# A change to a kernel

A Trainium2 kernel in raw Bass. Each change is traced through the code before it is run; then its result is given, and at the end why.

## The inputs

From the reference program:

~~~python
D_MODEL = 2048
BATCH = 1
SEQ = 256
DEPTH = 1
CTX_LEN = 256
GRID_W = 64
EPS = 1e-6
N_MOD = 6
CONV_DIM = 2048
CONV_WIDTH = 31
DN_HEADS = 16
DN_DK = 128
DN_DV = 128
DN_QK = DN_HEADS * DN_DK
DN_V = DN_HEADS * DN_DV
SHORT_CONV = 5
CHUNK = 64
PEER_HEADS = 8
PEER_KEYS = 128
PEER_EXPERTS = PEER_KEYS * PEER_KEYS
PEER_QDIM = 256
PEER_HALF = PEER_QDIM // 2
PEER_TOPK = 16
PEER_BLOCK = 128
COL_GLU = 2 * CONV_DIM
COL_QKV = 2 * DN_QK + DN_V
COL_Z = DN_V
COL_AB = 4 * DN_HEADS
COL_BR = 2 * D_MODEL
IN_COLS = COL_GLU + COL_QKV + COL_Z + COL_AB + COL_BR
BRANCH_WIDTH = 1024
N_BRANCH = 3
A_HEADS = 8
A_KEY = 128
A_VAL = BRANCH_WIDTH // A_HEADS
A_FDIM = A_HEADS * A_KEY
A_CHUNK = 64
B_HEADS = 8
B_HDIM = BRANCH_WIDTH // B_HEADS
B_CONV = 4
B_C = 8.0
C_HDIM = 64
C_HEADS = BRANCH_WIDTH // C_HDIM
C_GROUPS = 2
C_STATE = 128
C_CONV = 4
C_CHUNK = 128
C_CONV_DIM = BRANCH_WIDTH + 2 * C_GROUPS * C_STATE
IN_COLS_2 = sum(SPLITS)
_first_inputs = second_inputs
def setup_inputs(seed=0):
    out = dict(first_inputs(seed))
    for name, value in second_inputs(seed + 1).items():
        if name != "x":
            out[name + "_2"] = value
    return out
def setup_inputs(seed=0):
    import zlib
    import numpy as np
    out = dict(_drawn_inputs(seed))
    spreads = {}
    factors = {'conv_b': 3.73,
     'conv_ln_g': 2.973,
     'conv_ln_b': 5.666,
     'dn_norm_g': 3.004,
     'ssd_d_2': 28.961}
    for name, (base, spread) in spreads.items():
        noise = np.random.default_rng([zlib.crc32(name.encode()), seed]).standard_normal(out[name].shape)
        drawn = base * np.exp(spread * noise) if base else spread * noise
        out[name] = jnp.asarray(drawn.astype(out[name].dtype))
    for name, factor in factors.items():
        out[name] = (out[name] * factor).astype(out[name].dtype)
    return out
~~~

## The kernel

This version passes the check below. Parts that the changes do not touch are left out, as marked.

~~~python
import concourse.bass as bass
from concourse import mybir
from contextlib import ExitStack
P = 128
D = 2048
KT = D // P
L = 256
EPS = 1e-6
SLOTS = 4
HEADS = 16
SHORT = 5
WIDTH = 31
ROWW = 64
# ... lines 14 to 31 left out
def flat(ap):
    return ap.rearrange("p s c -> p (s c)")
# ... lines 34 to 37 left out
        sem = lambda name: ctx.enter_context(nc.semaphore(name))
        at = -(-nc.sbuf_base // 32) * 32
# ... lines 40 to 43 left out
        self.cols = sb("cols", [P, NCOLS])
# ... lines 45 to 57 left out
        self.gsum, self.kdec, self.etot, self.negegc = (tables[:, m, :] for m in range(4))
# ... lines 59 to 65 left out
        self.inverse_out, self.rows_out, self.spilled = sem("inverse_blocks_out"), sem("decay_rows_out"), sem("spilled")
# ... lines 67 to 71 left out
    def sem(self, stage, name):
        if stage not in self.stage_sems:
            taken = self.stage_sems[stage] = []
            def finish():
                self.nc.clear_and_free_semaphores(taken)
                self.nc.all_engine_barrier()
            stage.callback(finish)
        self.stage_sems[stage].append(self.nc.alloc_semaphore(name))
        return self.stage_sems[stage][-1]
    def t(self, slot, n):
        return self.arena[:, slot:slot + n, :]
# ... lines 83 to 183 left out
def split(k, name, src, hi, lo, slots=KT, saves=0):
# ... lines 185 to 222 left out
        src = following3 if following is None else following
# ... lines 224 to 228 left out
        sem = k.raw_loaded[r] if following is None else k.slot_loaded[r]
# ... lines 230 to 295 left out
def prologue(k, first_weights):
    nc = k.nc
    CH = 512
# ... lines 299 to 301 left out
        sem = lambda n: k.sem(stage, n)
        cols_in, chunk_in = sem("cols_in"), [sem(f"mod_chunk_in{i}") for i in range(8)]
        silu_done, step, kept, turned, out_done = (sem(f"mod_{s}") for s in ("silu", "step", "kept", "turned", "out"))
        rows_of = lambda at: flat(k.t(160, 16)[:, at, :])[0:2, :]
        both = k.silu_c[:].rearrange("p (b t) -> p t b", b=2)
# ... lines 307 to 376 left out
def rms_norm(k, name, src, dst, tmp, n, parts, wait_tokens=False):
    nc = k.nc
    with ExitStack() as stage:
        sem = lambda s: k.sem(stage, f"{name}_{s}")
        squared, added, root, inverse, scaled, written = (sem(s) for s in (
            "squared", "added", "root", "inverse", "scaled", "written"))
# ... lines 383 to 416 left out
def grid_conv_side(k):
    out = {}
    CH = 512
    PIECES = 8
    first = 2 * D // CH * 4
# ... lines 422 to 446 left out
        src = k.t(64, 16).rearrange("p s (r w) -> p s r w", w=ROWW)
        dst = k.t(144, 16).rearrange("p s (r w) -> p s r w", w=ROWW)
# ... lines 449 to 490 left out
        at = COL_AT["b_mod"][0] + 32
# ... lines 492 to 497 left out
def channel_norm(k, name, tile, tiles, per_sum, n, scale, bias, tmp0, before=None, after=None, beside=None):
# ... lines 499 to 501 left out
    bank = (lambda r: k.ps[r]) if per_sum == 1 else (lambda r: k.ps[0])
    nafter = 2 if after is not None else 1
    with ExitStack() as stage:
        sem = lambda s: k.sem(stage, f"{name}_{s}")
        activated, squared, summed, root, inverse, scaled = (sem(s) for s in (
            "activated", "squared", "summed", "root", "inverse", "scaled"))
# ... lines 508 to 548 left out
def short_conv(k, dve, step, freed, pairs, tmp):
    taps = [SHORT // 2] + [q for q in range(SHORT) if q != SHORT // 2]
    bufs = len(tmp)
    for p, pair in enumerate(pairs):
        for n, q in enumerate(taps):
            for b, (slot, width, w0, j) in enumerate(pair):
# ... lines 555 to 559 left out
                if n == 0:
                    if 2 * p + b >= bufs:
                        dve.wait_ge(freed, 2 * p + b - bufs + 1)
                    ins = dve.tensor_scalar(o, x, w, None, ALU.mult)
                else:
# ... lines 565 to 567 left out
                    ins = dve.scalar_tensor_tensor(out=o[:, :, a:z], in0=x[:, :, a + s:z + s], scalar=w,
# ... lines 569 to 575 left out
def query_stage(k, w, hi, lo, w_next):
# ... lines 577 to 584 left out
    with ExitStack() as stage:
        sem = lambda n: k.sem(stage, f"query_{n}")
# ... lines 587 to 659 left out
        def _(dve):
# ... lines 661 to 665 left out
            done = 0
# ... lines 667 to 679 left out
def conv_stage(k, w, following3, scratch):
# ... lines 681 to 692 left out
    rows, norm_rows = k.t(28, 1)[:, 0, 0:P], k.t(28, 1)[:, 0, P:2 * P]
    with ExitStack() as stage:
        sem = lambda n: k.sem(stage, f"conv_{n}")
        tile_ready, tile_kept, ln_root, ln_scaled_first, ln_scaled, ln_done, step, kept = (sem(n) for n in (
            "tile_ready", "tile_kept", "ln_root", "ln_inverse", "ln_scaled", "ln_done", "step", "kept"))
        wab_in, tri_in, product, a_step, v_step, turned, cums, sign_set, rows_turned, rows_kept = (sem(n) for n in (
# ... lines 699 to 706 left out
        def _(sp):
# ... lines 708 to 723 left out
            for j in range(2, 9):
                load(j)
                if j == 8:
                    sp.wait_ge(rows_kept, 1)
                    for c in range(4):
                        for d in range(2):
                            at = 32 * c + 16 * d
                            dst = bass.AP(scratch["g"].tensor, (4 * d + c) * P, [[8 * P, HEADS], [1, P]])
# ... lines 732 to 761 left out
        def _(pe):
            def sums(first, last):
                for n in range(first, last):
                    pe.wait_ge(sq_done, n + 1)
                    wide = 4 if n < HEADS else 2
# ... lines 767 to 823 left out
        def _(act):
# ... lines 825 to 827 left out
            def keep(n):
                p, b = n // 2, n % 2
                slot, width, _w0, j = pairs[p][b]
                act.wait_ge(step, 10 * p + 9 + b)
                act.activation(k.t(slot + width * j, width), k.t(tmp[n % 4], width), ACT.Silu).then_inc(kept, 1)
# ... lines 833 to 872 left out
            act.activation(k.kdec, k.kdec, ACT.Exp).then_inc(a_step, 1)
            act.activation(k.etot, k.etot, ACT.Exp).then_inc(a_step, 1)
            act.activation(k.negegc, k.gsum, ACT.Exp).then_inc(a_step, 1)
            act.wait_ge(rows_turned, 1)
            act.copy(rows, k.ps[5][:, 256:256 + P]).then_inc(rows_kept, 1)
# ... lines 878 to 905 left out
        def _(dve):
# ... lines 907 to 934 left out
            dve.wait_ge(turned, 1)
# ... lines 936 to 941 left out
            dve.tensor_tensor(k.kdec, k.etot, k.gsum, ALU.subtract).then_inc(v_step, 1)
            dve.wait_ge(v_step, 8)
            kd = k.kdec.rearrange("p (c r) -> p c r", c=4)
# ... lines 945 to 947 left out
            dve.tensor_scalar(k.negegc, k.negegc, -1.0, None, ALU.mult).then_inc(v_step, 1)
# ... lines 949 to 961 left out
CHUNKS = 4
# ... lines 963 to 965 left out
ORDER = ((2, 3, 0, 1), (3, 2, 1, 0))
def matrix_of(dram, h):
# ... lines 968 to 973 stand in the diff
    tiles = w.shape[0]
    four_d = lambda slot: flat(k.t(slot, 4)).rearrange("p (d c t) -> p d c t", c=4, d=2)
# ... lines 976 to 979 left out
    turned = flat(k.t(184, 4))
    prod = k.t(188, 1)[:, 0, :]
# ... lines 982 to 987 stand in the diff
    percol = lambda ap, h, c, d: ap[:, 32 * c + 16 * d + h:32 * c + 16 * d + h + 1]
# ... lines 989 to 993 left out
    with ExitStack() as stage:
        sem = lambda n: k.sem(stage, f"prep_{n}")
        sem2 = lambda n: [sem(f"{n}{b}") for b in range(2)]
        mask_in, diff_done, relu_done, e_done, eg_done, kk_ready, n_done, attn_done, qg_done, masked, zeroed = (
            sem(n) for n in ("mask_in", "diff_done", "relu_done", "decay_done", "row_exp_done", "kk_ready",
# ... lines 999 to 1004 stand in the diff
            sp.wait_ge(k.rows_out, 16 * 8)
            def rows_in(h):
# ... lines 1007 to 1009 left out
                src = bass.AP(scratch["g"].tensor, h * ROW_GAP, [[0, P], [1, ROW_GAP]])
                sp.dma_start(grow[h % 2].rearrange("p d c t -> p (d c t)"), src).then_inc(grow_in[h % 2], 16)
            def blocks_in(n):
                b, d = n // 2, n % 2
                for m in range(2):
                    sp.wait_ge(m_out[m], 16 * 4 * (b + 1))
                if n >= 2:
                    sp.wait_ge(k.inverse_out, 32 * (n - 1))
                for c in range(CHUNKS):
                    sp.dma_start(blk[n % 2][32 * c:32 * c + 32].rearrange("p (i j) -> p i j", j=32),
                                 blocks_of(scratch["m"], b, d, c)).then_inc(blk_in[n % 2], 16)
            def inverse_out(n):
                sp.wait_ge(sub_done, n + 1)
                for m, src in enumerate((blk[n % 2], turned)):
                    dst = bass.AP(scratch["inv"].tensor, (4 * m + n) * P * 1024, [[1024, P], [1, 1024]])
                    sp.dma_start(dst, src).then_inc(k.inverse_out, 16)
# ... lines 1026 to 1028 left out
            for j in range(tiles):
                for i in (2 * j - 5, 2 * j - 4):
# ... lines 1031 to 1033 left out
                    for h in at_half(i, 4):
                        sp.wait_ge(n_done, h + 1)
                        sp.dma_start(matrix_of(scratch["m"], h), m_[h % 2].rearrange("p d c t -> p (d c t)")
                                     ).then_inc(m_out[h % 2], 16)
                    for h in at_half(i, 6):
                        sp.wait_ge(masked, h + 1)
                        sp.wait_ge(qg_done, h + 1)
                        sp.dma_start(scratch["aq"][h], aq[h % 2]).then_inc(aq_out[h % 2], 16)
# ... lines 1042 to 1044 left out
                for n in range(4):
                    if j == (17, 17, 36, 41)[n]:
# ... lines 1047 to 1052 stand in the diff
        def _(pe):
            def products(h):
# ... lines 1055 to 1058 left out
                if h >= 2:
                    pe.wait_ge(attn_done, h - 1)
# ... lines 1061 to 1079 left out
        def _(act):
# ... lines 1081 to 1085 left out
            def evacuate(j):
# ... lines 1087 to 1089 left out
                if j == 32:
                    for b in range(2):
                        act.wait_ge(m_out[b], 16 * HEADS // 2)
# ... lines 1093 to 1099 left out
            def row_exp(h):
# ... lines 1101 to 1105 left out
                act.activation(wide(qg[h % 2]), wide(grow[h % 2][:, :, 0:2]), ACT.Exp).then_inc(eg_done, 1)
# ... lines 1107 to 1110 left out
            def differences(h, d):
                act.wait_ge(grow_in[h % 2], 16 * (h // 2 + 1))
                act.wait_ge(attn_done, h - 1)
                act.wait_ge(n_done, h - 1)
                for c in range(CHUNKS):
                    ins = act.activation(e[h % 2][:, d, c, :], grow[h % 2][:, d, c, :], ACT.Relu,
                                         bias=percol(k.gsum, h, c, d), scale=-1.0)
                if d == 1:
                    ins.then_inc(relu_done, 1)
            def decays(h, d):
                act.wait_ge(relu_done, h + 1)
                for c in range(CHUNKS):
                    ins = act.activation(e[h % 2][:, d, c, :], e[h % 2][:, d, c, :], ACT.Exp,
                                         bias=lnbeta(h, c, d), scale=-1.0)
                if d == 1:
                    ins.then_inc(e_done, 1)
# ... lines 1127 to 1147 left out
        def _(pool):
            def clear(n):
                pool.wait_ge(blk_in[n % 2], 64 * (n // 2 + 1))
                x = blk[n % 2]
                for half in (16, 8, 4, 2, 1):
                    pairs = 16 // half
                    rows, cols = (half, 0) if n % 2 == 0 else (0, half)
                    at = bass.AP(x.tensor, x.offset + rows * 32 + cols,
                                 [list(x.ap[0]), [66 * half, pairs], [32, half], [1, half]])
                    pool.memset(at, 0.0)
                diag = bass.AP(x.tensor, x.offset, [list(x.ap[0]), [33, 32]])
                pool.memset(diag, 1.0).then_inc(zeroed, 1)
            for n in range(4):
                clear(n)
                if n == 1:
                    for b in range(2):
                        pool.wait_ge(m_out[b], 16 * 8)
# ... lines 1165 to 1170 stand in the diff
                dve.wait_ge(k.hi_done, 2 * (s + j) + q + 1)
                dve.tensor_tensor(k.staged(1, q), k.raw(j % 2)[:, q * 1024:(q + 1) * 1024], k.staged(0, q),
                                  ALU.subtract).then_inc(k.lo_done, 1)
            def differences(h):
                dve.wait_ge(grow_in[h % 2], 16 * (h // 2 + 1))
                if h >= 2:
                    dve.wait_ge(attn_done, h - 1)
                for d in range(2):
                    ins = dve.tensor_tensor(e[h % 2][:, d], gsum4[:, :, d, h:h + 1].broadcast_to([P, CHUNKS, P]),
                                            grow[h % 2][:, d], ALU.subtract)
                ins.then_inc(diff_done, 1)
            def matrices(h):
                dve.wait_ge(e_done, h + 1)
                dve.wait_ge(kk_ready, h + 1)
                if h >= 2:
                    dve.wait_ge(m_out[h % 2], 16 * (h // 2))
                kk = k.ps[4 + h % 2][:].unsqueeze(1).broadcast_to([P, 2, 512])
                dve.scalar_tensor_tensor(out=wide(m_[h % 2]), in0=kk, scalar=-1.0, in1=wide(e[h % 2]), op0=ALU.mult,
                                         op1=ALU.mult).then_inc(n_done, 1)
            def attention(h):
# ... lines 1191 to 1193 left out
                dve.tensor_tensor(wide(attn[h % 2]), qk, wide(e[h % 2][:, :, 0:2]), ALU.mult).then_inc(attn_done, 1)
                dve.tensor_tensor(wide(qg[h % 2]), wide(qg[h % 2]), q, ALU.mult).then_inc(qg_done, 1)
            def causal(h):
                if h == 0:
                    dve.wait_ge(mask_in, 16)
                dve.wait_ge(attn_done, h + 1)
                dve.tensor_tensor(attn[h % 2], attn[h % 2], incl, ALU.mult).then_inc(masked, 1)
            steps = [0]
            def substitute():
                for n in range(4):
                    v = blk[n % 2].rearrange("p (i j) -> p i j", j=32)
                    dve.wait_ge(zeroed, n + 1)
                    for i in range(30):
                        t = 30 - i if n % 2 == 0 else 1 + i
                        r, c = (slice(0, t), slice(t + 1, 32)) if n % 2 == 0 else (slice(t + 1, 32), slice(0, t))
# ... lines 1209 to 1221 left out
                    if n > 0:
                        dve.wait_ge(k.inverse_out, 32 * n)
# ... lines 1224 to 1251 left out
def delta_scan(k, y_slot, gate_slot, z_slot, hi_slot, lo_slot, scratch):
    nc = k.nc
    four = lambda ap: ap.rearrange("p (c t) -> p c t", t=P)
    both = lambda ap: ap.rearrange("p (d c t) -> p d c t", d=2, t=P)
    flat4 = lambda ap: ap.rearrange("p c t -> p (c t)")
    at = lambda slot, n: flat(k.t(slot, n))
    mat = both(at(16, 4))
    invt = [both(at(20 + 4 * b, 4)) for b in range(2)]
    ksc = [both(at(28 + 4 * b, 4)) for b in range(2)]
    kneg, wt = both(at(36, 4)), both(at(40, 4))
# ... lines 1262 to 1267 stand in the diff
    attn, qg = ([a[:, 512 * m:512 * m + 512].rearrange("p (d c t) -> p d c t", c=2, d=2) for a in aq] for m in range(2))
    pair = at(192, 2).rearrange("p (m d t) -> p m d t", m=2, d=2)
    state, vn = ([pair[:, m, d, :] for d in range(2)] for m in range(2))
    key = lambda h: four(flat(k.t(80 + 2 * h, 2)))
    bank = lambda b: four(k.ps[b][:])
    S, O = (0, 1), (2, 3)
    o = lambda h: k.t(lo_slot + h, 1)[:, 0, :]
    square, root = k.t(194, 1)[:, 0, :], k.t(195, 1)[:, 0, :]
    W0, W1, X5, T0, T1, Y5, Z5, X6, N, Z6 = range(10)
    sums = lambda h: k.ps[4 + (USES * (h + 1) + (N if h + 1 < HEADS else W0)) % 4][:, 0:L]
# ... lines 1278 to 1283 stand in the diff
    quarter = lambda b: slice(32 * b, 32 * b + 32)
    LOW, HIGH = slice(0, 64), slice(64, 128)
    with ExitStack() as stage:
        sem = lambda n: k.sem(stage, f"dn_{n}")
        sem2 = lambda n: [sem(f"{n}{d}") for d in range(2)]
        zeroed, mat_in, y_in = (sem(n) for n in ("invt_zeroed", "matrix_in", "y_in"))
        v_in, aq_in, plain_in, turned_in = (sem2(n) for n in ("v_in", "attn_in", "inverse_in", "inverse_turned_in"))
        n5_set, n6_set, d5_set, r5_set, d6_set, r6_set, invt_set = (sem(n) for n in (
            "n5_set", "n6_set", "d5_set", "r5_set", "d6_set", "r6_set", "invt_set"))
        tr_ready, ksc_done, kneg_done, vtok_done, w_ready, o_ready, o_kept, gated = (sem(n) for n in (
            "turned", "k_scaled", "k_negated", "v_kept", "w_ready", "o_ready", "o_kept", "gated"))
# ... lines 1295 to 1297 left out
        x5_ready, x5_kept, y5_ready, y5_kept, z5_ready, x6_ready, x6_kept, z6_ready = (sem(n) for n in (
            "x5_ready", "x5_kept", "y5_ready", "y5_kept", "z5_ready", "x6_ready", "x6_kept", "z6_ready"))
        z5_kept, z6_kept, w_kept = (sem2(n) for n in ("z5_kept", "z6_kept", "w_kept"))
        new_ready, vn_done, snew_ready, s_done = (sem2(n) for n in ("new_ready", "vn_done", "snew_ready", "s_done"))
        block = stage.enter_context(nc.Block())
# ... lines 1303 to 1320 stand in the diff
                sp.dma_start(flat4(vst[n % 2]), scratch["v"][:, 2 * n:2 * n + 2].rearrange("p s c -> p (s c)")).then_inc(v_in[n % 2], 16)
            def attention_in(n):
                if n >= 2:
# ... lines 1324 to 1331 stand in the diff
            matrix_in(1)
            values_in(1)
            for n in range(1, HEADS):
                if n + 1 < HEADS:
                    if n + 1 == 8:
                        sp.wait_ge(k.inverse_out, 32 * 4)
                    inverses_in(n + 1)
                    matrix_in(n + 1)
                    values_in(n + 1)
                attention_in(n)
                if n == 1:
# ... lines 1343 to 1366 stand in the diff
                    for d in range(2):
                        pool.wait_ge(new_ready[d], 4 * (n - 1))
                    pool.wait_ge(w_ready, n - 1)
# ... lines 1370 to 1384 stand in the diff
                pe.wait_ge(v_in[n % 2], 16 * (n // 2 + 1))
                if n >= 1:
# ... lines 1387 to 1389 left out
                for c in range(CHUNKS):
                    pe.transpose(ahead(n, T0)[:, c, :], key(n)[:, c, :], k.ident[:])
                for c in range(CHUNKS):
                    mm = pe.transpose(ahead(n, T1)[:, c, :], vst[n % 2][:, c, :], k.ident[:])
                mm.then_inc(tr_ready, 1)
            def level(out, lhs, rhs, ready):
                for c in range(CHUNKS):
# ... lines 1397 to 1411 stand in the diff
                level(ahead(n, Y5), r5, x5, y5_ready)
            def z5_(n):
# ... lines 1414 to 1427 stand in the diff
                    pe.wait_ge(z5_kept[d], n + 1)
# ... lines 1429 to 1434 stand in the diff
                                       stop=True)
                mm.then_inc(w_ready, 1)
# ... lines 1437 to 1442 stand in the diff
                    for d in range(2):
                        pe.wait_ge(w_kept[d], h + 1)
# ... lines 1445 to 1448 left out
                for d in range(2):
# ... lines 1450 to 1452 left out
                    mm = pe.matmul(bank(S[d])[:, 1, :], invt[h % 2][:, d, c, :], vtok[h % 2][:, c, :], start=True,
                                   stop=(s == 0))
                    if s > 0:
                        mm = pe.matmul(bank(S[d])[:, 1, :], wt[:, d, c, :], state[d], start=False, stop=True)
                    mm.then_inc(new_ready[d], 1)
                if s >= 2:
                    for d in range(2):
                        c = ORDER[d][s]
                        mm = pe.matmul(bank(O[c])[:, 0, :], state[d], qg[h % 2][:, d, c, :], start=(s == 2), stop=False)
                        if s == 2:
                            mm.then_inc(o_ready2[d], 1)
            def old(h, s):
                for d in range(2):
                    c = ORDER[d][s]
                    pe.wait_ge(vn_done[d], 4 * h + s + 1)
                    if s < 3:
                        pe.matmul(bank(S[d])[:, 2, :], ksc[h % 2][:, d, c, :], vn[d], start=True,
                                  stop=True).then_inc(snew_ready[d], 1)
                if s >= 2:
                    for d in range(2):
                        c = ORDER[d][s]
                        mm = pe.matmul(bank(O[c])[:, 0, :], vn[d], attn[h % 2][:, d, c, :], start=False, stop=(s == 3))
                    if s == 3:
                        mm.then_inc(o_ready, 1)
            def norm_sums(h):
                pe.wait_ge(squared, h + 1)
                if h + 2 < HEADS:
                    pe.wait_ge(vtok_done, h + 3)
                if h == HEADS - 1:
# ... lines 1482 to 1489 stand in the diff
            for h in range(HEADS):
                after = h + 1 < HEADS
# ... lines 1492 to 1500 left out
                if after:
                    y5_(h + 1)
# ... lines 1503 to 1516 left out
        def _(act):
            def vnew(h, s):
                for d in range(2):
                    act.wait_ge(new_ready[d], 4 * h + s + 1)
                    act.copy(vn[d], bank(S[d])[:, 1, :]).then_inc(vn_done[d], 1)
            def values(n):
                act.wait_ge(tr_ready, n + 1)
                if n >= 2:
                    for d in range(2):
                        act.wait_ge(new_ready[d], 4 * (n - 1))
                act.copy(vtok[n % 2], ahead(n, T1)).then_inc(vtok_done, 1)
            def x5_out(n):
                act.wait_ge(x5_ready, n + 1)
                if n >= 1:
                    act.wait_ge(z5_ready, n)
                act.copy(x5, ahead(n, X5)).then_inc(x5_kept, 1)
            def x6_out(n):
                act.wait_ge(x6_ready, n + 1)
                if n >= 1:
                    act.wait_ge(z6_ready, n)
                act.copy(x6, ahead(n, X6)).then_inc(x6_kept, 1)
# ... lines 1538 to 1544 stand in the diff
                act.copy(r6[quarter(2), :, quarter(3)], z[quarter(2), :, quarter(3)]).then_inc(z5_kept[0], 1)
            def z6_out(n):
                act.wait_ge(z6_ready, n + 1)
                act.copy(invt[n % 2][LOW, 0, :, HIGH], ahead(n, Z6)[LOW, :, HIGH]).then_inc(z6_kept[0], 1)
# ... lines 1549 to 1557 left out
                act.activation(root, sums(h), ACT.Sqrt, bias=k.eps[:, 0:1], scale=1.0 / P).then_inc(rooted, 1)
            def high(h):
# ... lines 1560 to 1568 stand in the diff
                vnew(h, 0)
                if h > 0:
# ... lines 1571 to 1574 left out
                if n < HEADS:
                    values(n)
# ... lines 1577 to 1592 left out
        def _(dve):
            def scaled(n, dst, table, done):
                dve.wait_ge(tr_ready, n + 1)
                for d in range(2):
# ... lines 1597 to 1610 stand in the diff
                dve.tensor_copy(r6[quarter(1), :, quarter(0)], z[quarter(1), :, quarter(0)]).then_inc(z5_kept[1], 1)
            def z6_out(n):
                dve.wait_ge(z6_ready, n + 1)
                dve.tensor_copy(invt[n % 2][HIGH, 1, :, LOW], ahead(n, Z6)[HIGH, :, LOW]).then_inc(z6_kept[1], 1)
            def w_kept_(h):
                dve.wait_ge(w_ready, h + 1)
                for d in range(2):
                    src = side(h, W0 + d)
                    if d == 1:
                        ins = dve.tensor_copy(wt[:, d, 0:3, :], src[:, 0:3, :])
                    else:
                        dve.tensor_copy(wt[:, d, 3, :], src[:, 3, :])
                        ins = dve.tensor_copy(wt[:, d, 0:2, :], src[:, 0:2, :])
                    ins.then_inc(w_kept[d], 1)
            def new_state(h, s):
                for d in range(2):
                    c = ORDER[d][s]
                    dve.wait_ge(snew_ready[d], 3 * h + s + 1)
                    if s == 0:
                        dve.tensor_copy(state[d], bank(S[d])[:, 2, :]).then_inc(s_done[d], 1)
                    else:
# ... lines 1632 to 1634 left out
                        dve.scalar_tensor_tensor(out=state[d], in0=state[d], scalar=percol(k.etot, h, c, d),
                                                 in1=bank(S[d])[:, 2, :], op0=ALU.mult, op1=ALU.add).then_inc(s_done[d], 1)
            def outputs(h):
                dve.wait_ge(o_ready, h + 1)
                for c in range(2):
                    dve.tensor_copy(o(h)[:, c * P:(c + 1) * P], bank(O[c])[:, 0, :]).then_inc(o_kept, 1)
# ... lines 1641 to 1651 left out
            def low(h):
                dve.wait_ge(o_high, h + 1)
                dve.tensor_tensor(k.r(lo_slot + h, 1)[:, 0, :], o(h), k.r(hi_slot + h, 1)[:, 0, :],
# ... lines 1655 to 1665 stand in the diff
                new_state(h, 0)
                if h > 1:
# ... lines 1668 to 1670 left out
                if n < HEADS:
                    scaled(n, ksc[n % 2], k.kdec, ksc_done)
                new_state(h, 1)
                if n < HEADS:
                    y5_out(n)
                    scaled(n, kneg, k.negegc, kneg_done)
# ... lines 1677 to 1705 left out
def output_stage(k, weights, o_hi, o_lo, br_slot, y_slot, x_slot, following3, x_saved):
# ... lines 1707 to 1714 left out
    with ExitStack() as stage:
        sem = lambda n: k.sem(stage, f"outs_{n}")
        x_in, gated, merged, m_high, m_low, x_done, squared, spread, summed, root, inverted, row_ready, scaled, t_high, t_low = (
# ... lines 1718 to 1863 left out
def expert_input(k, u, hi, lo, q_slot, key_slot, score_slot, w_slot, acts_dram, v):
# ... lines 1865 to 1880 left out
    with ExitStack() as stage:
        sem = lambda n: k.sem(stage, f"peer_{n}")
        scored, copied, step, tail, exp_done, turned, columns, hots, placed, hots_read, kept = (sem(n) for n in (
# ... lines 1884 to 1887 left out
        def _(sp):
# ... lines 1889 to 1892 left out
            def spill(t0, g, r, buffer):
                sp.wait_ge(k.tile_out, g * SLOTS + (e0 + t0 + r + 1))
                dst = acts_dram[t0 + r] if isinstance(g, int) else acts_dram[
# ... lines 1896 to 1921 left out
        def _(pe):
# ... lines 1923 to 1954 left out
            def plain(t0, g):
# ... lines 1956 to 2186 left out
        added, weighted, a_high, a_low, x_in, kept, kept2, turned = (k.sem(stage, f"expert_{n}") for n in (
            "added", "acts_weighted", "acts_high", "acts_low", "x_in", "tokens0_kept", "tokens1_kept", "turned"))
# ... lines 2189 to 2191 left out
        both, ones_gains = k.norm_cols[:, 0:16], k.norm_cols[:, 16:48].rearrange("p (m c) -> p m c", c=2)
        total = lambda m: k.t(sum_slot + m, 1)[:, 0, :]
        scaled = lambda m: k.t(scaled_slot + m, 1)[:, 0, :]
# ... lines 2195 to 2360 left out
    wide = lambda slot, c: flat(k.t(slot + 4 * c, 4))
    tile = lambda slot, j: k.t(slot + j, 1)[:, 0, :]
    fs, t1s, keys, sums = F_AT, 148, 132, 140
    one = tile(172, 0)
# ... lines 2365 to 2402 left out
        sem = lambda n: k.sem(stage, f"mix_{n}")
# ... lines 2404 to 2410 left out
        masks_in, turned, vtok_done, diff_done, e_done, qk_done, scored, masked, summed, off_ready, off_done, o_ready, o_done = (
            sem(n) for n in ("masks_in", "turned", "vtok_done", "diff_done", "e_done", "qk_done", "scored", "masked",
                             "summed", "off_ready", "off_done", "o_ready", "o_done"))
# ... lines 2414 to 2420 left out
        n_act, n_dve, row_set, scaled, h_high, h_low, wdt_in, wdt_high, wdt_low, dt_ready, final_done, x_out = (sem(n) for n in (
            "norm_act", "norm_dve", "row_set", "norm_scaled", "h_high", "h_low", "wdt_in", "wdt_high", "wdt_low", "dt_ready",
            "final_done", "x_out"))
# ... lines 2424 to 3119 left out
        sem = lambda n: k.sem(stage, f"final_{n}")
        x_in, gated, added, squared, prescaled, summed, root, inverted, row_ready, scaled, stored = (sem(n) for n in (
            "x_in", "gated", "added", "squared", "prescaled", "summed", "root", "inverted", "row_ready",
            "scaled", "stored"))
# ... lines 3124 to 3243 left out
        scratch = {n: nc.dram_tensor(f"delta_{n}", shape, F32).ap() for n, shape in (
            ("v", (P, 32, L)), ("y", (P, KT, L)), ("g", (P, P)), ("norm", (96, P)), ("m", (HEADS * HEAD_GAP,)), ("aq", (HEADS, P, 1024)),
            ("inv", (2 * HEADS * 32 * 1024,)))}
        def keep(slot, count, func=ACT.Copy):
# ... lines 3248 to 3311 left out
    cols = {
        "c": a["c"], "c_ctx": a["c_ctx"], "norm1_g": a["norm1_g"], "norm2_g": a["norm2_g"],
        "b_mod": a["b_mod"], "conv_b": a["conv_b"], "ln_g": a["conv_ln_g"], "ln_b": a["conv_ln_b"],
        "dn_g": a["dn_norm_g"], "final_g": a["final_g"], "norm_w": a["norm_w_2"], "hgrn_g": a["hgrn_norm_w_2"],
        "rg_cb": a["rglru_conv_b_2"], "rg_cw": a["rglru_conv_w_2"], "ba": a["rglru_ba_2"],
        "bx": a["rglru_bx_2"], "lam": a["rglru_lambda_2"], "ssd_cw": a["ssd_conv_w_2"],
# ... lines 3318 to 3367 left out
~~~

## The check

Each version is built for the chip and then run in the instruction-level simulator with its race detector on. The run must end, and the outputs must be finite and agree with the reference within bounds. A version can fail by a data race, a semaphore race, a deadlock, NaN or inf, wrong values, a read of memory that it has not written, or a refusal by the build. The simulator fills memory that was never written with NaN and refuses most reads of bytes that still belong to an earlier tile.

## Change 1, to the kernel above

~~~diff
--- before.py
+++ after.py
@@ -968,6 +968,27 @@
     return bass.AP(dram.tensor, h * HEAD_GAP, [[ROW_GAP, P], [1, ROW_GAP]])
 def blocks_of(dram, b, d, c):
     return bass.AP(dram.tensor, 8 * b * HEAD_GAP + (CHUNKS * d + c) * P, [[BLOCK_GAP, 32], [ROW_GAP, 32], [1, 32]])
+def compact_inverse(dram, n, m):
+    first = 4 * m * P + (n // 8) * 2 * P + (n % 8) * 4
+    return bass.AP(dram.tensor, first * 1024, [[32, P], [32 * 1024, 8], [1, 32]])
+def from_diagonal(pool, dst, src, use, done):
+    for b in range(4):
+        at = slice(32 * b, 32 * b + 32)
+        ins = pool.tensor_copy(dst[at, :, at], src[at, use[b]])
+    ins.then_inc(done, 1)
+def off_diagonal5(pool, dst, mat, done):
+    for d, b, c in ((0, 0, 1), (1, 1, 0), (0, 2, 3), (1, 3, 2)):
+        rows, cols = slice(32 * b, 32 * b + 32), slice(32 * c, 32 * c + 32)
+        ins = pool.tensor_copy(dst[rows, :, cols], mat[rows, d, :, cols])
+    ins.then_inc(done, 1)
+def off_diagonal6(pool, dst, mat, done):
+    for b, d, cols in ((0, 0, slice(64, 128)), (1, 0, slice(64, 128)), (2, 1, slice(0, 64)), (3, 1, slice(0, 64))):
+        rows = slice(32 * b, 32 * b + 32)
+        ins = pool.tensor_copy(dst[rows, :, cols], mat[rows, d, :, cols])
+    ins.then_inc(done, 1)
+PLAIN, TURNED = (0, 1, 0, 1), (1, 0, 1, 0)
+PLAIN6, TURNED6 = (0, 0, 1, 1), (1, 1, 0, 0)
+FIRST_MAT, FIRST_PLAIN, FIRST_TURNED = 164, 168, 169
 def delta_prepare(k, w, hi, lo, slot_of, following3, scratch):
     nc = k.nc
     s, e0 = k.raws, k.evacs
@@ -982,6 +1003,10 @@
     wide = lambda ap: ap.rearrange("p d c t -> p d (c t)")
     incl = k.dt_raw[:].rearrange("p (d t) -> p d t", d=2).unsqueeze(2).broadcast_to([P, 2, 2, P])
     four = lambda b: k.ps[b][:].rearrange("p (c t) -> p c t", t=P)
+    n5, n6, d5, r5, d6, r6 = (flat(k.t(144 + 2 * m, 2)).rearrange("p (c t) -> p c t", t=P) for m in range(6))
+    first_mat = flat(k.t(FIRST_MAT, 4)).rearrange("p (d c t) -> p d c t", d=2, t=P)
+    first_plain, first_turned = (k.t(slot, 1).rearrange("p s (d c t) -> p (s d) c t", d=2, t=32)
+                                 for slot in (FIRST_PLAIN, FIRST_TURNED))
     key = lambda h: flat(k.t(80 + 2 * h, 2)).rearrange("p (c t) -> p c t", t=P)
     query = lambda h: flat(k.t(160 + h, 1)).rearrange("p (c t) -> p c t", t=P)
     gsum4 = k.gsum.rearrange("p (c d h) -> p c d h", c=CHUNKS, d=2)
@@ -999,6 +1024,7 @@
                              "matrix_done", "attn_done", "qg_done", "attn_masked", "blocks_zeroed"))
         grow_in, m_out, aq_out, blk_in = (sem2(n) for n in ("rows_in", "matrix_out", "attn_out", "blocks_in"))
         sub_step, sub_done, late_zeroed = sem("sub_step"), sem("sub_done"), sem("late_zeroed")
+        first_in, first_set = sem("first_head_in"), sem("first_head_set")
         block = stage.enter_context(nc.Block())
         @block.sync
         def _(sp):
@@ -1047,6 +1073,16 @@
                         blocks_in(n)
                     if j == (35, 40, 45, 99)[n]:
                         inverse_out(n)
+                if j == 42:
+                    for b in range(2):
+                        sp.wait_ge(m_out[b], 16 * HEADS // 2)
+                    sp.wait_ge(attn_done, HEADS)
+                    sp.wait_ge(qg_done, HEADS)
+                    sp.wait_ge(k.inverse_out, 32 * 2)
+                    sp.dma_start(flat(k.t(FIRST_MAT, 4)), matrix_of(scratch["m"], 0)).then_inc(first_in, 16)
+                    for m, dst in enumerate((first_turned, first_plain)):
+                        sp.dma_start(dst.rearrange("p d c t -> p (d c) t"),
+                                     compact_inverse(scratch["inv"], 0, m)).then_inc(first_in, 16)
             load_next(k, sp, None, following3, s + tiles)
             inverse_out(3)
         @block.tensor
@@ -1165,6 +1201,15 @@
                         pool.wait_ge(attn_done, HEADS)
                     pool.memset(flat(k.t(144, 8)), 0.0)
                     pool.memset(flat(k.t(152, 8)), 0.0).then_inc(late_zeroed, 1)
+            pool.wait_ge(late_zeroed, 1)
+            pool.wait_ge(zeroed, 4)
+            pool.wait_ge(first_in, 48)
+            from_diagonal(pool, d5, first_plain, PLAIN, first_set)
+            off_diagonal5(pool, n5, first_mat, first_set)
+            from_diagonal(pool, r5, first_turned, TURNED, first_set)
+            off_diagonal6(pool, n6, first_mat, first_set)
+            from_diagonal(pool, d6, first_plain, PLAIN6, first_set)
+            from_diagonal(pool, r6, first_turned, TURNED6, first_set)
         @block.vector
         def _(dve):
             def low(j, q):
@@ -1262,6 +1307,7 @@
     plain, turned = ([at(44 + 2 * m + b, 1).rearrange("p (d c t) -> p d c t", d=2, t=32) for b in range(2)] for m in range(2))
     USES = 10
     n5, n6, d5, r5, d6, r6, x5, x6 = (four(at(144 + 2 * m, 2)) for m in range(8))
+    first_turned = k.t(FIRST_TURNED, 1).rearrange("p s (d c t) -> p (s d) c t", d=2, t=32)
     vtok = [four(at(176 + 2 * b, 2)) for b in range(2)]
     vst = [four(at(180 + 2 * b, 2)) for b in range(2)]
     aq = [at(184 + 4 * b, 4) for b in range(2)]
@@ -1278,6 +1324,8 @@
     def side(n, use):
         return bank(4 + (USES * n + use) % 4)
     def ahead(n, use):
+        if n == 0 and use in (T0, T1):
+            return bank(O[use - T0])
         return side(n - 1, use)
     col = lambda ap, h, d: ap.rearrange("p (c d h) -> p c d h", c=CHUNKS, d=2)[:, :, d, h:h + 1].broadcast_to([P, CHUNKS, P])
     percol = lambda ap, h, c, d: ap[:, 32 * c + 16 * d + h:32 * c + 16 * d + h + 1]
@@ -1303,18 +1351,17 @@
         @block.sync
         def _(sp):
             def matrix_in(n):
-                if n >= 1:
-                    sp.wait_ge(n5_set, n)
-                    sp.wait_ge(n6_set, n)
+                if n >= 2:
+                    sp.wait_ge(n5_set, n - 1)
+                    sp.wait_ge(n6_set, n - 1)
                 sp.dma_start(mat.rearrange("p d c t -> p (d c t)"), matrix_of(scratch["m"], n)).then_inc(mat_in, 16)
             def inverses_in(n):
-                if n >= 2:
-                    sp.wait_ge(d6_set, n - 1)
-                    sp.wait_ge(r6_set, n - 1)
+                if n >= 3:
+                    sp.wait_ge(d6_set, n - 2)
+                    sp.wait_ge(r6_set, n - 2)
                 for m, (dst, done) in enumerate(((turned, turned_in), (plain, plain_in))):
-                    first = 4 * m * P + (n // 8) * 2 * P + (n % 8) * 4
-                    src = bass.AP(scratch["inv"].tensor, first * 1024, [[32, P], [32 * 1024, 8], [1, 32]])
-                    sp.dma_start(dst[n % 2].rearrange("p d c t -> p (d c) t"), src).then_inc(done[n % 2], 16)
+                    sp.dma_start(dst[n % 2].rearrange("p d c t -> p (d c) t"),
+                                 compact_inverse(scratch["inv"], n, m)).then_inc(done[n % 2], 16)
             def values_in(n):
                 if n >= 2:
                     sp.wait_ge(tr_ready, n - 1)
@@ -1324,8 +1371,6 @@
                     sp.wait_ge(o_ready, n - 1)
                 sp.dma_start(aq[n % 2], scratch["aq"][n]).then_inc(aq_in[n % 2], 16)
             sp.wait_ge(k.inverse_out, 32 * 2)
-            inverses_in(0)
-            matrix_in(0)
             values_in(0)
             attention_in(0)
             inverses_in(1)
@@ -1343,24 +1388,20 @@
                     sp.dma_start(k.t(y_slot, 16), scratch["y"]).then_inc(y_in, 16)
         @block.gpsimd
         def _(pool):
-            def from_diagonal(dst, src, use, done):
-                for b in range(4):
-                    ins = pool.tensor_copy(dst[quarter(b), :, quarter(b)], src[quarter(b), use[b]])
-                ins.then_inc(done, 1)
-            for n in range(HEADS):
-                pool.wait_ge(plain_in[n % 2], 16 * (n // 2 + 1))
-                if n >= 1:
-                    pool.wait_ge(x5_ready, n)
-                from_diagonal(d5, plain[n % 2], (0, 1, 0, 1), d5_set)
-                pool.wait_ge(mat_in, 16 * (n + 1))
-                for d, b, c in ((0, 0, 1), (1, 1, 0), (0, 2, 3), (1, 3, 2)):
-                    ins = pool.tensor_copy(n5[quarter(b), :, quarter(c)], mat[quarter(b), d, :, quarter(c)])
-                ins.then_inc(n5_set, 1)
-                pool.wait_ge(turned_in[n % 2], 16 * (n // 2 + 1))
-                if n >= 1:
-                    pool.wait_ge(y5_ready, n)
-                    pool.wait_ge(z5_ready, n)
-                from_diagonal(r5, turned[n % 2], (1, 0, 1, 0), r5_set)
+            pool.wait_ge(zeroed, 1)
+            for b in range(4):
+                ins = pool.tensor_copy(invt[0][quarter(b), :, :, quarter(b)], first_turned[quarter(b)])
+            ins.then_inc(invt_set, 1)
+            for n in range(1, HEADS):
+                pool.wait_ge(plain_in[n % 2], 16 * ((n + 1) // 2))
+                pool.wait_ge(x5_ready, n)
+                from_diagonal(pool, d5, plain[n % 2], PLAIN, d5_set)
+                pool.wait_ge(mat_in, 16 * n)
+                off_diagonal5(pool, n5, mat, n5_set)
+                pool.wait_ge(turned_in[n % 2], 16 * ((n + 1) // 2))
+                pool.wait_ge(y5_ready, n)
+                pool.wait_ge(z5_ready, n)
+                from_diagonal(pool, r5, turned[n % 2], TURNED, r5_set)
                 if n < 2:
                     pool.wait_ge(zeroed, n + 1)
                 else:
@@ -1370,15 +1411,11 @@
                 for b in range(4):
                     ins = pool.tensor_copy(invt[n % 2][quarter(b), :, :, quarter(b)], turned[n % 2][quarter(b)])
                 ins.then_inc(invt_set, 1)
-                if n >= 1:
-                    pool.wait_ge(x6_ready, n)
-                for b, d, wide in ((0, 0, HIGH), (1, 0, HIGH), (2, 1, LOW), (3, 1, LOW)):
-                    ins = pool.tensor_copy(n6[quarter(b), :, wide], mat[quarter(b), d, :, wide])
-                ins.then_inc(n6_set, 1)
-                from_diagonal(d6, plain[n % 2], (0, 0, 1, 1), d6_set)
-                if n >= 1:
-                    pool.wait_ge(z6_ready, n)
-                from_diagonal(r6, turned[n % 2], (1, 1, 0, 0), r6_set)
+                pool.wait_ge(x6_ready, n)
+                off_diagonal6(pool, n6, mat, n6_set)
+                from_diagonal(pool, d6, plain[n % 2], PLAIN6, d6_set)
+                pool.wait_ge(z6_ready, n)
+                from_diagonal(pool, r6, turned[n % 2], TURNED6, r6_set)
         @block.tensor
         def _(pe):
             def turn(n):
@@ -1397,15 +1434,18 @@
                     mm = pe.matmul(out[:, c, :], lhs[:, c, :], rhs[:, c, :], start=True, stop=True)
                 mm.then_inc(ready, 1)
             def x5_(n):
-                pe.wait_ge(n5_set, n + 1)
-                pe.wait_ge(d5_set, n + 1)
+                if n >= 1:
+                    pe.wait_ge(n5_set, n)
+                if n >= 1:
+                    pe.wait_ge(d5_set, n)
                 if n >= 3:
                     pe.wait_ge(rooted, n - 2)
                 elif n >= 1:
                     pe.wait_ge(vtok_done, n)
                 level(ahead(n, X5), n5, d5, x5_ready)
             def y5_(n):
-                pe.wait_ge(r5_set, n + 1)
+                if n >= 1:
+                    pe.wait_ge(r5_set, n)
                 pe.wait_ge(x5_kept, n + 1)
                 if n >= 1:
                     pe.wait_ge(w_kept[1], n)
@@ -1414,14 +1454,18 @@
                 pe.wait_ge(x5_kept, n + 1)
                 level(ahead(n, Z5), x5, r5, z5_ready)
             def x6_(n):
-                pe.wait_ge(n6_set, n + 1)
-                pe.wait_ge(d6_set, n + 1)
+                if n >= 1:
+                    pe.wait_ge(n6_set, n)
+                if n >= 1:
+                    pe.wait_ge(d6_set, n)
                 pe.wait_ge(y5_kept, n + 1)
-                pe.wait_ge(ksc_done, 2 * (n + 1))
-                pe.wait_ge(kneg_done, 2 * (n + 1))
+                if n >= 1:
+                    pe.wait_ge(ksc_done, 2 * (n + 1))
+                    pe.wait_ge(kneg_done, 2 * (n + 1))
                 level(ahead(n, X6), n6, d6, x6_ready)
             def z6_(n):
-                pe.wait_ge(r6_set, n + 1)
+                if n >= 1:
+                    pe.wait_ge(r6_set, n)
                 pe.wait_ge(x6_kept, n + 1)
                 pe.wait_ge(y5_kept, n + 1)
                 for d in range(2):
@@ -1429,6 +1473,9 @@
                 level(ahead(n, Z6), x6, r6, z6_ready)
             def w_(h):
                 pe.wait_ge(x6_kept, h + 1)
+                if h == 0:
+                    pe.wait_ge(ksc_done, 2)
+                    pe.wait_ge(kneg_done, 2)
                 for d in range(2):
                     for c in ORDER[d][1:]:
                         mm = pe.matmul(side(h, W0 + d)[:, c, :], kneg[:, d, c, :], invt[h % 2][:, d, c, :], start=True,
@@ -1437,6 +1484,7 @@
             def new(h, s):
                 if s == 0:
                     pe.wait_ge(invt_set, h + 1)
+                    pe.wait_ge(vtok_done, h + 1)
                     for d in range(2):
                         pe.wait_ge(z6_kept[d], h + 1)
                 if s == 1:
@@ -1482,8 +1530,8 @@
                     pe.wait_ge(rooted, h)
                 pe.matmul(sums(h), k.ones[:], square, start=True, stop=True).then_inc(summed, 1)
             x5_(0)
+            y5_(0)
             turn(0)
-            y5_(0)
             z5_(0)
             x6_(0)
             z6_(0)
@@ -1538,7 +1586,8 @@
             def z5_out(n):
                 act.wait_ge(z5_ready, n + 1)
                 act.wait_ge(invt_set, n + 1)
-                act.wait_ge(r6_set, n + 1)
+                if n >= 1:
+                    act.wait_ge(r6_set, n)
                 z = ahead(n, Z5)
                 for b in (0, 2):
                     act.copy(invt[n % 2][quarter(b), 0, :, quarter(b + 1)], z[quarter(b), :, quarter(b + 1)])
@@ -1560,9 +1609,9 @@
                 act.wait_ge(normed, h + 1)
                 act.activation(k.r(hi_slot + h, 1)[:, 0, :], o(h), ACT.Copy).then_inc(o_high, 1)
             x5_out(0)
-            values(0)
             z5_out(0)
             x6_out(0)
+            values(0)
             z6_out(0)
             for h in range(HEADS):
                 n = h + 1
@@ -1597,14 +1646,16 @@
                     dve.tensor_tensor(dst[:, d], ahead(n, T0), col(table, n, d), ALU.mult).then_inc(done, 1)
             def y5_out(n):
                 dve.wait_ge(y5_ready, n + 1)
-                dve.wait_ge(d6_set, n + 1)
+                if n >= 1:
+                    dve.wait_ge(d6_set, n)
                 y = ahead(n, Y5)
                 dve.tensor_copy(d6[quarter(1), :, quarter(0)], y[quarter(1), :, quarter(0)])
                 dve.tensor_copy(d6[quarter(2), :, quarter(3)], y[quarter(2), :, quarter(3)]).then_inc(y5_kept, 1)
             def z5_out(n):
                 dve.wait_ge(z5_ready, n + 1)
                 dve.wait_ge(invt_set, n + 1)
-                dve.wait_ge(r6_set, n + 1)
+                if n >= 1:
+                    dve.wait_ge(r6_set, n)
                 z = ahead(n, Z5)
                 for b in (1, 3):
                     dve.tensor_copy(invt[n % 2][quarter(b), 1, :, quarter(b - 1)], z[quarter(b), :, quarter(b - 1)])
@@ -1655,11 +1706,11 @@
                                   ALU.subtract).then_inc(o_low, 1)
             for b in range(2):
                 dve.memset(invt[b].rearrange("p d c t -> p (d c t)"), 0.0).then_inc(zeroed, 1)
-            scaled(0, ksc[0], k.kdec, ksc_done)
-            scaled(0, kneg, k.negegc, kneg_done)
             y5_out(0)
             z5_out(0)
             z6_out(0)
+            scaled(0, kneg, k.negegc, kneg_done)
+            scaled(0, ksc[0], k.kdec, ksc_done)
             for h in range(HEADS):
                 n = h + 1
                 w_kept_(h)
~~~

### Trace

1. Inventory in diff order.
- New module helpers: `compact_inverse`, `from_diagonal`, `off_diagonal5/6`, the use tuples, and slots 164 (4 slots), 168, 169.
- `delta_prepare`: views of n5..r6 at slots 144-155, `first_mat`, `first_plain`, `first_turned`; semaphores `first_in`, `first_set`; three DMAs at `j == 42`; six pool builds at the end of the pool stream.
- `delta_scan`: a `first_turned` view; `ahead(0, T0/T1)` moves to banks 2 and 3.
- SP: thresholds in `matrix_in` and `inverses_in` drop by one; head 0's loads go away.
- Pool: only invt[0] for head 0, loop from 1.
- PE: set waits guarded by `n >= 1`; head 0's ksc/kneg waits move to `w_`; `vtok_done` added in `new`; `turn(0)` after `y5_(0)`.
- ACT and DVE: `r6_set`/`d6_set` guards; `values(0)` and `scaled(0, ...)` later.

2. Are the slots free at `j == 42`? `query(h)` is slot 160+h, so 164-169 hold queries 4 to 9. Readers are the PE products and DVE's `qg` multiply. SP waits `attn_done` 16 and `qg_done` 16; attention h consumes the query product of head h, and the `qg` multiply increments `qg_done`. Both kinds of reader are finished. Destinations of `evacuate` come from `slot_of`, whose values are left out; nothing printed writes 164-169 after the queries.

3. Is the DMA source landed? `matrix_of(scratch["m"], 0)` follows `m_out[b]` at 128 on both semaphores, which is all eight stores of each parity. The inverse of head 0 lies in block sets n=0 and n=1: first row m*512, eight steps of 32 rows, 256 rows. `k.inverse_out` 64 is reached by four DMAs of 16, and `inverse_out(2)` is issued only at j=45, after this point. So 64 cannot be met by other DMAs. The index arithmetic is the old code's, and m=0 still goes to the turned copy.

4. Can SP stall for ever there? At j=41 `blocks_in(3)` already waits `m_out` 128 on both and `inverse_out` 64. `attn_done` 16 is what pool waits for before clear(2), and `inverse_out(2)` comes later at j=45. The aq stores, issued by head at their halves, also wait `qg_done` on SP. The last heads' matrices had to be stored before `blocks_in(2)` at j=36, since it waits all of `m_out`; six tiles remain for attention of head 15. The exact `at_half` table is left out, but the added waits look comfortably met.

5. Pool builds. Streams: clear(0), clear(1), memsets of 144-159 (`late_zeroed`), clear(2), clear(3), then waits `late_zeroed` 1, `zeroed` 4, `first_in` 48. Three DMAs share `first_in`, and 48 is the full sum, so no partial count passes. The Trainium skill's GPSIMD page warns that consecutive Pool instructions are no barrier between cores; here each copy has source and destination on the same 32 partitions, so each core reads its own 16. Shapes: `src[at, use[b]]` is [32,4,32] and `dst[at,:,at]` is [32,4,32]; `mat[rows,d,:,cols]` is [32,4,32] or [32,4,64]. All operands are in SBUF, legal for this engine. Off-diagonal zeros of 144-159 come from the memsets.

6. `first_set` is never waited on. Does anything order these copies with the scan's readers? The scan's PE reads n5/d5 with no wait at head 0. The stage ends with the Block closing, then `clear_and_free_semaphores` and `all_engine_barrier`. How the Block exit drains pool is not printed; the barrier stands between the stages, and the increments ride on the copies themselves. This stays the soft spot.

7. SP counts in the scan. `matrix_in(1)` has no wait: mat was last used by nobody, as head 0 has its own copy. `matrix_in(2)` waits `n5_set` and `n6_set` at 1, which head 1 now sets. `inverses_in(3)` waits 1 = head 1, same buffer; `inverses_in(2)` needs none, buffer 0 being unused. n=15 waits 13, head 13. Pool side: head 1 waits `plain_in[1]` 16; head 2 `plain_in[0]` 16; head 3 32; head 14 7*16; head 15 8*16. Each equals the number of loads of that parity. `mat_in` 16*n also matches.

8. Who could overwrite slot 169 before pool copies it into invt[0]? The y load into `y_slot` runs at n=1 on SP, after `matrix_in(2)`, which waits `n6_set` 1; pool issues that build after the invt[0] copies, on the same cores. Output slots are written after `new(0, 0)`, which waits `invt_set` 1. Even if one of those regions is 160, the order holds. The copy itself waits `zeroed` 1, the first memset, which is invt[0]; head 1 waits 2.

9. Banks for head 0. X5: 4+(-8 mod 4)=4; Y5: 7; Z5: 4; X6: 5; Z6: 7; T0, T1: 2, 3. Z5 after X5 is covered by `x5_kept`; Z6 after Y5 by `y5_kept`. X6 in bank 5 no longer follows T0, so dropping its ksc/kneg waits there is sound. `w_(0)` writes banks 4 and 5 after `z5_kept` (waited in `z6_`) and `x6_kept`.

10. Are banks 2 and 3 free again before output products at s=2? T0's readers are closed by `ksc_done` 2 and `kneg_done` 2 in `w_(0)`, T1's by `vtok_done` 1 in `new(0, 0)`. `new(0, 1)` waits `w_kept`, so `w_(0)` precedes s=2 on PE.

11. Does `old(0, 0)` read ksc[0] before it is ready? The PE loop lines are left out. `w_` reads invt, whose last parts are waited through `z6_kept` in `new(h, 0)`, so `w_` likely follows that. DVE runs `w_kept_(h)` ahead of `new_state(h, 0)`, fitting new, w, old. The printed lines do not show old first.

12. Deadlock among the prologue streams? PE: x5, y5 (`x5_kept`, ACT first), turn (`v_in`), z5, x6 (`y5_kept`, DVE first after memsets), z6 (`x6_kept`, `z5_kept`). ACT: x5, z5 (`invt_set`), x6, values (`tr_ready`, issued before z5), z6. DVE: memsets, y5, z5, z6, kneg, ksc. Every wait names something earlier in another stream; `w_(0)` comes after DVE's tail.

13. Head 1 against head 0: d5/n5 wait `x5_ready` 1, r5 waits `y5_ready` and `z5_ready` 1, n6/d6 `x6_ready` 1, r6 `z6_ready` 1. Guarded consumer waits become n for head n, matching sets that start at head 1; `invt_set` still counts head 0, so n+1 is right.

14. Weighing: no counter, bank or slot disagrees in the printed lines. The riskiest new access is PE's unwaited read of n5/d5 built by pool in the previous stage; the stage end's `self.nc.all_engine_barrier()` closes it. Remaining doubts are the left-out `slot_of` values and PE loop order. The forecast is that the version passes.

Verdict before the run: it passes the check (chance of passing: 80 in 100).

### Result

The version passed the check. It also gave the right result on a Trainium2 chip.

## Why change 1 passed

A near version failed with a data race:

~~~text
RaceCondition: Serialization hazard (Pool instruction with Q7 core 2 writing SBUF partitions 32-47 then Pool instruction with Q7 core 0 writing SBUF partitions 32-47): the earlier instruction is Pool instruction #34 and engine Pool is only synchronized with Pool instructions through #28 when the current instruction issues; two Q7 cores both reading, or both writing, the same 16 SBUF partitions at the same time can corrupt data and hang the Pool engine (seen on trn2 hardware). Make the Pool engine wait for the earlier instruction's completion before it issues the current one.
Earlier instruction:
[cut]
~~~

From that version to this one:

~~~diff
--- before.py
+++ after.py
@@ -1203,4 +1203,5 @@
                     pool.memset(flat(k.t(152, 8)), 0.0).then_inc(late_zeroed, 1)
             pool.wait_ge(late_zeroed, 1)
+            pool.wait_ge(zeroed, 4)
             pool.wait_ge(first_in, 48)
             from_diagonal(pool, d5, first_plain, PLAIN, first_set)
~~~

The easiest place to break is the join in the Pool stream of `delta_prepare`. `clear(n)` writes `blk[n % 2]` across the partitions from start 0, so Q7 core 2 serves partitions 32-47. The new `from_diagonal` copies start at partition 32*b. Cores are counted from the operand's start, so for b=1 core 0 serves 32-47. Different addresses do not help: one writes `blk`, the other `d5`.

Pool order is no barrier between cores, as the Trainium skill's GPSIMD page says. `late_zeroed` covers only work up to the two memsets, and neither it nor `first_in` shows that `clear(3)` has completed. Each clear ends in `.then_inc(zeroed, 1)`, so `pool.wait_ge(zeroed, 4)` requires all four.

The near version lacks only that line, and its message names core 2 then core 0 on 32-47, with Pool synchronized only through #28 and the earlier instruction #34. Between the memsets that `late_zeroed` covers and the copies, Pool issues only `clear(2)` and `clear(3)`, so #34 belongs to one of them; the first copy that puts core 0 on 32-47 is the b=1 copy into `d5`.

After that, the six builds and the scan's printed Pool copies all use 32-partition operands at quarter starts, so each 16 partitions keep one core.

The trace in hindsight. The forecast was right, but the deciding risk was missed. Step 5 lists `zeroed` 4 among the waits yet never says what it prevents.

Step 5 is false in "so each core reads its own 16": with start 32, cores 0 and 1 serve 32-63, which cores 2 and 3 serve in the full-width clears. The partitions therefore change core between the clears and the copies.

Step 14 is false in naming PE's read of n5/d5 "the riskiest new access": the near version failed at the Pool join.

The counts recomputed in steps 3, 4, 7 and 9 hold. Steps 2, 4, 6, 10, 11 and 14 leaned on left-out lines; the pass settles for this version the doubts about `slot_of`, `at_half`, the Block's exit and the PE order.

To carry over. When Pool instructions on 32-partition slices are added after full-width ones, count the Q7 cores from each operand's start partition, and check that the last full-width instruction has completed before Pool issues the first slice, as here by a wait on a semaphore that it raises, or by an explicit drain or a barrier.
